# A change to a kernel

A Trainium2 kernel in raw Bass. Each change is traced through the code before it is run; then its result is given, and at the end why.

## The inputs

From the reference program:

~~~python
D_MODEL = 1024
BATCH = 1
SEQ = 512
DEPTH = 1
SB_HEADS = 8
SB_HEAD_DIM = 128
SB_WIDTH = SB_HEADS * SB_HEAD_DIM
SB_BLOCK = 128
GDN_HEADS = 8
GDN_HEAD_DIM = 128
GDN_WIDTH = GDN_HEADS * GDN_HEAD_DIM
GDN_CONV = 4
GDN_CHUNK = 64
PEER_HEADS = 8
PEER_N_KEYS = 128
PEER_N_EXPERTS = PEER_N_KEYS * PEER_N_KEYS
PEER_D_KEY = 256
PEER_HALF = PEER_D_KEY // 2
PEER_TOPK = 16
PEER_TOKEN_BLOCK = 128
IN_WIDTH = 3 * SB_WIDTH + 3 * GDN_WIDTH + GDN_WIDTH + 2 * GDN_HEADS + 2 * D_MODEL
EPS = 1e-6
N_MIXERS = 2
N_A_LAYERS = (DEPTH + N_MIXERS - 1) // N_MIXERS
N_B_LAYERS = DEPTH // N_MIXERS
A_HEADS = D_MODEL // 128
A_HEAD_DIM = 128
A_V_DIM = 128
Q_RANK = 256
KV_RANK = 256
IDX_HEADS = 8
IDX_DIM = 64
TOPK_MAX = 256
Q_BLOCK = 128
A_IN = Q_RANK + KV_RANK + IDX_DIM + IDX_HEADS
NUM_BUCKETS = 32
MAX_DISTANCE = 128
G_HEADS = 4
G_KD = D_MODEL // 2
G_VD = D_MODEL
G_DK = G_KD // G_HEADS
G_DV = G_VD // G_HEADS
G_RANK = 16
GATE_TAU = 16.0
CHUNK = 64
D_FF = 2816
CONV_WIDTH = 3
def setup_inputs(seed=0):
    out = dict(first_inputs(seed))
    for name, value in second_inputs(seed + 1).items():
        if name != "x":
            out[name + "_2"] = value
    return out
def setup_inputs(seed=0):
    import zlib
    import numpy as np
    out = dict(_drawn_inputs(seed))
    spreads = {}
    factors = {'sb_q_norm_w': 5.517,
     'sb_k_norm_w': 5.589,
     'gdn_out_norm_w': 3.811,
     'ffn_norm_w': 2.732,
     'rel_bias_2': 3.404,
     'a_g_cq_2': 3.614,
     'a_g_ckv_2': 3.582,
     'g_mix_2': 2.726,
     'f_conv_b_2': 7.211,
     'g_ffn_2': 3.005}
    for name, (base, spread) in spreads.items():
        noise = np.random.default_rng([zlib.crc32(name.encode()), seed]).standard_normal(out[name].shape)
        drawn = base * np.exp(spread * noise) if base else spread * noise
        out[name] = __import__('jax').numpy.asarray(drawn.astype(out[name].dtype))
    for name, factor in factors.items():
        out[name] = (out[name] * factor).astype(out[name].dtype)
    return out
~~~

## The kernel

This version passes the check below. Parts that the changes do not touch are left out, as marked.

~~~python
import numpy as np
import concourse.bass as bass
from concourse import mybir
from contextlib import ExitStack
F32 = mybir.dt.float32
F32R = mybir.dt.float32r
U32 = mybir.dt.uint32
ALU = mybir.AluOpType
ACT = mybir.ActivationFunctionType
AX = mybir.AxisListType
P = 128
S = 512
NT = S // P
D = 1024
KT = D // P
CH = 2048
# ... lines 17 to 30 left out
        self.sem, self.by, self.n, self.at, self.total = sem, by, 0, {}, 0
        Steps.every.append(self)
    def up(self, *key):
        self.n += self.by
        self.at[key] = self.n
        return self.sem, self.by
    def of(self, *key):
        return self.sem, self.at.get(key, 1) if Steps.counting else self.at[key]
    def end(self):
        return self.sem, self.total
class Ring:
    every = []
    def __init__(self, banks):
        self.banks, self.gone = banks, {}
        self.again()
        Ring.every.append(self)
    def again(self):
        self.n, self.holds, self.before, self.place = 0, {}, {}, {}
    def take(self, *key):
        i = self.n % len(self.banks)
        self.n += 1
        self.before[key], self.holds[i], self.place[key] = self.holds.get(i), key, self.banks[i]
        return self.banks[i]
    def bank(self, *key):
        return self.place[key]
    def out(self, steps, *key):
        got = steps.up(*key)
        self.gone[key] = (steps.sem, steps.n)
        return got
    def empty(self, *key):
        was = self.gone.get(self.before[key])
        return [was] if was else []
class Dry:
    def wait_ge(self, sem, value):
        pass
    def then_inc(self, sem, by):
        return self
# ... lines 68 to 72 left out
class Weights:
    def __init__(self, new, name, places, width=CH):
        self.places, self.items, self.parts, self.free = places, [], [], {}
# ... lines 76 to 80 left out
    def plan(self, *items):
        for kind, src, n in items:
            if kind == "parts":
                self.parts.append(len(self.items))
            self.items.append((kind, src, n))
        return self
    def tile(self, k):
        return self.raw[:, k % self.places, 0:self.items[k][2]]
    def dest(self, k):
        src, dst = self.items[k][1], self.tile(k)
        return dst.rearrange("p (a b) -> p a b", a=src.shape[1]) if len(src.shape) == 3 else dst
    def low(self, k):
        return self.lo_pool if k >= self.pool_from else self.lo_done
    def landed(self, k):
        return self.land[k % self.places].of(k)
    def pair(self, k):
        return [self.hl[self.parts.index(k) % 2][:, q, 0:self.items[k][2]] for q in range(2)]
    def used(self, k, steps, *key):
        self.free[k] = (steps, key)
# ... lines 100 to 105 left out
class New:
# ... lines 107 to 113 left out
    def sb(self, s, shape, dt=F32, scope=None):
        return (scope or self.scope).enter_context(self.nc.sbuf_tensor(self.name(s), shape, dt))
    def steps(self, stage):
        return [Steps(self.sem(f"{stage}_{q}_done")) for q in ("pe", "act", "dve", "pool")]
    def lands(self, s):
        return Steps(self.sem(s), 16)
def r32(ap):
    return ap.bitcast(F32)
def build(nc, a):
    ctx = ExitStack()
    new = New(nc, ctx)
    bank = ctx.enter_context(nc.psum_tensor("bank", [P, 8, 512], F32))
    banks = [bank[:, i, :] for i in range(8)]
# ... lines 127 to 131 left out
    x1 = new.sb("x1", [P, NT, D])
# ... lines 133 to 139 left out
    VO = a["vec_at"]
    vcol = lambda n, i=0, w=1: vec[:, VO[n] + i:VO[n] + i + w]
    blk = lambda t: slice(t * P, (t + 1) * P)
# ... lines 143 to 145 left out
    def fetch(e, W, k):
        if k >= len(W.items):
            return
        if k >= W.places:
            old = k - W.places
            e.wait_ge(*(W.low(old).of(old) if W.items[old][0] == "parts" else W.use_done(old)))
        e.dma_start(W.dest(k), W.items[k][1]).then_inc(*W.land[k % W.places].up(k))
    def split_hi(e, W, k):
        if k < len(W.items) and W.items[k][0] == "parts":
            e.wait_ge(*W.landed(k))
            if W.before(k) is not None:
                e.wait_ge(*W.use_done(W.before(k)))
            e.activation(W.pair(k)[0], W.tile(k), ACT.Copy).then_inc(*W.hi_done.up(k))
    def split_lo(e, W, k):
        if k < len(W.items) and W.items[k][0] == "parts":
            hi, lo = W.pair(k)
            e.wait_ge(*W.hi_done.of(k))
            e.tensor_tensor(lo, W.tile(k), r32(hi), ALU.subtract).then_inc(*W.low(k).up(k))
    def three(e, out, l, r, start, stop):
        e.matmul(out, l[0], r[0], start=start, stop=False)
        e.matmul(out, l[0], r[1], start=False, stop=False)
        return e.matmul(out, l[1], r[0], start=False, stop=stop)
    def proj_T(e, out, W, k, f):
        hi, lo = (x.rearrange("p (k f) -> p k f", k=KT) for x in W.pair(k))
        for kt in range(KT):
            i = three(e, out, (hi[:, kt, blk(f)], lo[:, kt, blk(f)]), (HH[:, kt, :], HL[:, kt, :]),
                      kt == 0, kt == KT - 1)
        return i
    def proj_rows(e, out, W, k, tb):
        hi, lo = (x.rearrange("p (k f) -> p k f", k=KT) for x in W.pair(k))
        for kt in range(KT):
# ... lines 177 to 179 left out
    def whole_T(e, out, w, f, src):
        for k in range(8):
            i = e.matmul(out, w[:, k, blk(f)], src(k), start=k == 0, stop=k == 7)
        return i
    def square_x(e, A, xs, tb):
        e.activation(xs[tb], x1[:, tb, :], ACT.Square, accum_out=small[:, tb:tb + 1]).then_inc(*A.up("ss", tb))
    def var_x(e, A, V, t0, n):
        e.wait_ge(*A.of("ss", t0 + n - 1))
        e.tensor_scalar(small[:, 4 + t0:4 + t0 + n], small[:, t0:t0 + n], 1.0 / D, EPS, ALU.mult,
                        ALU.add).then_inc(*V.up("var", t0))
    def root_x(e, A, V, t0, n):
        e.wait_ge(*V.of("var", t0))
        e.activation(small[:, 4 + t0:4 + t0 + n], small[:, 4 + t0:4 + t0 + n], ACT.Sqrt).then_inc(*A.up("root", t0))
    def scale_x(e, A, V, xs, t0, n):
        e.wait_ge(*A.of("root", t0))
        e.reciprocal(small[:, 4 + t0:4 + t0 + n], small[:, 4 + t0:4 + t0 + n]).then_inc(*V.up("rstd", t0))
        e.wait_ge(*V.of("rstd", t0))
        for tb in range(t0, t0 + n):
            e.tensor_scalar(xs[tb], x1[:, tb, :], small[:, 4 + tb:5 + tb], None,
                            ALU.mult).then_inc(*V.up("xs", tb))
    def turn_x(e, T, V, R, xs):
        for kt in range(KT):
            b = R.take("x", kt)
            for s in R.empty("x", kt):
                e.wait_ge(*s)
            for tb in range(NT):
                if kt == 0:
                    e.wait_ge(*V.of("xs", tb))
                i = e.transpose(b[:, blk(tb)], xs[tb][:, blk(kt)], ident)
            i.then_inc(*T.up("x", kt))
    def high_x(e, T, A, R, scale_of):
        for kt in range(KT):
            e.wait_ge(*T.of("x", kt))
            e.activation(HH[:, kt, :], R.bank("x", kt)[:, :], ACT.Copy,
                         scale=scale_of(kt)).then_inc(*A.up("hi", kt))
    def low_x(e, A, V, R, scale_of):
        for kt in range(KT):
            e.wait_ge(*A.of("hi", kt))
            e.scalar_tensor_tensor(out=HL[:, kt, :], in0=R.bank("x", kt)[:, :], scalar=scale_of(kt),
                                   in1=r32(HH[:, kt, :]), op0=ALU.mult,
                                   op1=ALU.subtract).then_inc(*R.out(V, "x", kt))
    def shifted_x(e, T, A, V, R, tmps, scale_of, bias_of):
        for kt in range(KT):
            e.wait_ge(*T.of("x", kt))
            if kt >= 2:
                e.wait_ge(*V.of("lo", kt - 2))
            e.activation(tmps[kt % 2], R.bank("x", kt)[:, :], ACT.Identity, scale=scale_of(kt),
                         bias=bias_of(kt)).then_inc(*R.out(A, "x", kt))
    def split_x(e, A, V, tmps):
        for kt in range(KT):
            e.wait_ge(*A.of("x", kt))
            e.tensor_copy(HH[:, kt, :], tmps[kt % 2]).then_inc(*V.up("hi", kt))
            e.wait_ge(*V.of("hi", kt))
            e.tensor_tensor(HL[:, kt, :], tmps[kt % 2], r32(HH[:, kt, :]),
                            ALU.subtract).then_inc(*V.up("lo", kt))
    def all_done(e, *stage):
        for steps in stage:
            if steps.total:
                e.wait_ge(*steps.end())
    mix = ExitStack()
    new.scope = mix
    W = Weights(new, "w", 3)
    W.hl = [new.sb(f"whl{i}", [P, 2, CH], F32R) for i in range(2)]
    for p in range(4):
# ... lines 244 to 253 stand in the diff
    R1 = Ring(banks)
    with ExitStack() as ph:
        xn = new.sb("xn", [P, NT, D], scope=ph)
        xs1 = [xn[:, tb, :] for tb in range(NT)]
    def sp_norm1(e):
        for tb in range(NT):
            e.dma_start(x1[:, tb, :], a["x"][0, blk(tb), :]).then_inc(*x_land[tb].up("x"))
        e.dma_start(cst[:, :, :], a["consts"]).then_inc(*c_land.up("c"))
        e.dma_start(vec[:, 0:a["vecs"].shape[1]], a["vecs"]).then_inc(*v_land.up("v"))
        for k in range(3):
            fetch(e, W, k)
    def act_norm1(e):
        T, A, V, G = N1
        for tb in range(NT):
            e.wait_ge(*x_land[tb].of("x"))
            square_x(e, A, xs1, tb)
        root_x(e, A, V, 0, NT)
        e.wait_ge(*v_land.of("v"))
        high_x(e, T, A, R1, lambda kt: vcol("mix_norm_w", kt))
    def dve_norm1(e):
        T, A, V, G = N1
# ... lines 275 to 280 left out
        T, A, V, G = N1
# ... lines 282 to 286 left out
    cin = [new.sb(f"cin{i}", [P, S + 3]) for i in range(2)]
    qkv = [[new.sb(f"gq{i}", [P, S]) for i in range(8)]]
    GP = new.steps("gdn_proj")
    def pe_gdn_proj(e, R, g, seg):
        T, A, V, G = GP
        if seg < 8:
            k = 12 + 4 * g + seg // 2
            if seg % 2 == 0:
                e.wait_ge(*W.low(k).of(k))
# ... lines 296 to 298 left out
            proj_T(e, b[:, :], W, k, seg % 2).then_inc(*T.up("gp", g, seg))
            if seg % 2:
                W.used(k, T, "gp", g, seg)
        if seg in (11, 13):
            for f in range(2):
# ... lines 304 to 308 left out
                e.matmul(b[:, :], ones, cin[f][:, 3:], start=True, stop=True).then_inc(*T.up("gn", g, i))
    def act_gdn_proj(e, R, g, seg):
        T, A, V, G = GP
        Q = qkv[g % 2]
        if seg < 8:
# ... lines 314 to 316 left out
            if seg >= 6:
                if g >= 2:
                    e.wait_ge(*GH[2].of("og", 2 * (g - 2) + seg % 2))
                e.activation(Q[seg][:, :], R.bank("gp", g, seg)[:, :], ACT.Copy).then_inc(*R.out(A, "gp", g, seg))
            else:
# ... lines 322 to 327 left out
                e.activation(cin[seg % 2][:, 3:], R.bank("gp", g, seg)[:, :],
                             ACT.Copy).then_inc(*R.out(A, "gp", g, seg))
# ... lines 330 to 333 left out
        if seg in (10, 12):
            for f in range(2):
# ... lines 336 to 338 left out
                e.activation(cin[f][:, 3:], Q[i][:, :], ACT.Square).then_inc(*A.up("sq", g, i))
        if seg in (11, 13):
            e.preload_act_table_set(LN_SET)
            for f in range(2):
# ... lines 343 to 347 left out
                e.activation(cin[f][:, 3:], cin[f][:, 3:], ACT.Exp, scale=-0.5).then_inc(*A.up("rs", g, i))
    def dve_gdn_proj(e, R, g, seg):
        T, A, V, G = GP
# ... lines 351 to 353 left out
        if seg < 6:
            c, at = cin[seg % 2], ((seg // 2) * 8 + g * 2 + seg % 2) * 4
            if g >= 2:
                e.wait_ge(*GH[2].of("og", 2 * (g - 2) + seg % 2))
# ... lines 358 to 361 left out
            e.scalar_tensor_tensor(out=Q[seg][:, :], in0=c[:, 1:S + 1], scalar=vcol("conv", at + 1),
                                   in1=Q[seg][:, :], op0=ALU.mult, op1=ALU.add).then_inc(*V.up("cv1", g, seg))
# ... lines 364 to 379 left out
    SB = new.steps("sb")
# ... lines 381 to 386 left out
        new.scope = ph
# ... lines 388 to 400 left out
    new.scope = mix
    def pe_sb_norm(e, pair, wi):
        T, A, V, G = SB
# ... lines 404 to 409 left out
        T, A, V, G = SB
# ... lines 411 to 417 left out
        T, A, V, G = SB
# ... lines 419 to 424 left out
    def pe_sb_proj(e, pair, seg):
        T, A, V, G = SB
# ... lines 427 to 438 left out
        elif seg < 6:
# ... lines 440 to 445 left out
            for i in range(2):
                last = proj_rows(e, b[:, i * 256:(i + 1) * 256], W, k, 2 * half + i)
# ... lines 448 to 453 left out
        T, A, V, G = SB
# ... lines 455 to 489 left out
        T, A, V, G = SB
# ... lines 491 to 523 left out
        T, A, V, G = SB
# ... lines 525 to 544 left out
        T, A, V, G = SB
# ... lines 546 to 561 left out
        T, A, V, G = SB
# ... lines 563 to 575 left out
        T, A, V, G = SB
# ... lines 577 to 580 left out
        T, A, V, G = SB
# ... lines 582 to 605 left out
        T, A, V, G = SB
# ... lines 607 to 627 left out
        T, A, V, G = SB
# ... lines 629 to 661 left out
        for pair in range(4):
# ... lines 663 to 676 left out
        for pair in range(4):
# ... lines 678 to 688 left out
        T, A, V, G = GP
# ... lines 690 to 693 left out
        for pair in range(4):
# ... lines 695 to 705 left out
        for pair in range(4):
# ... lines 707 to 716 left out
        for pair in range(4):
# ... lines 718 to 724 left out
    GH = new.steps("gdn")
# ... lines 726 to 729 left out
    o_gd = new.sb("o_gd", [P, 8, S])
    with ExitStack() as ph:
        new.scope = ph
# ... lines 733 to 736 left out
    new.scope = mix
# ... lines 738 to 740 left out
        T, A, V, G = GH
# ... lines 742 to 860 left out
        T, A, V, G = GH
# ... lines 862 to 892 left out
    def dve_gdn_head(e, h, seg):
        T, A, V, G = GH
# ... lines 895 to 922 left out
        if 3 <= seg < 3 + 2 * LV:
# ... lines 924 to 930 left out
            else:
                if l < LV - 1:
                    e.wait_ge(*T.of("x", h, l))
                    e.tensor_tensor(B["X"][:, :, :], B["X"][:, :, :], in4(R3.bank("x", h, l)),
                                    ALU.subtract).then_inc(*R3.out(V, "x", h, l))
                e.wait_ge(*T.of("xt", h, l))
                e.tensor_tensor(B["XT"][:, :, :], B["XT"][:, :, :], in4(R3.bank("xt", h, l)),
                                ALU.subtract).then_inc(*R3.out(V, "xt", h, l))
        if 16 <= seg < 24:
            tb, second = divmod(seg - 16, 2)
            s, vn = St[f], B["L"][:, tb, :]
            if tb and not second:
                e.wait_ge(*T.of("sv", h, tb))
                e.tensor_tensor(vn, vn, R3.bank("sv", h, tb)[:, 0:P], ALU.subtract).then_inc(*R3.out(V, "sv", h, tb))
            if second and tb < NT - 1:
# ... lines 946 to 949 left out
                else:
                    e.scalar_tensor_tensor(out=s[:, :], in0=s[:, :], scalar=B["EG"][:, tb, P - 1:P], in1=b[:, 0:P],
                                           op0=ALU.mult, op1=ALU.add).then_inc(*R3.out(V, "ss", h, tb))
        if seg == 24:
# ... lines 954 to 959 left out
            e.tensor_tensor(o, o, head_q(h)[3][:, :], ALU.mult).then_inc(*V.up("og", h))
    def pool_gdn_head(e, h, seg):
        T, A, V, G = GH
# ... lines 963 to 969 left out
        if seg == 1:
# ... lines 971 to 973 left out
            e.tensor_tensor(B["X"][:, :, :], B["X"][:, :, :], cb("ident"), ALU.add).then_inc(*G.up("X", h))
# ... lines 975 to 977 left out
            e.tensor_tensor(B["XT"][:, :, :], B["XT"][:, :, :], cb("ident"), ALU.add).then_inc(*G.up("XT", h))
# ... lines 979 to 1003 left out
                dve_gdn_head(e, 2 * g + 1, seg)
                if g < 3:
                    dve_gdn_proj(e, R3, g + 1, seg)
    def pool_gdn(e):
        all_done(e, *SB[0:4], *os_land)
        for g in range(4):
            for seg in range(3):
                pool_gdn_head(e, 2 * g, seg)
                pool_gdn_head(e, 2 * g + 1, seg)
    def sp_gdn(e):
        for g in range(1, 4):
            for seg in range(8):
# ... lines 1016 to 1095 stand in the diff
            e.wait_ge(*A.of("cond"))
        e.wait_ge(*aw_land[m % 3].of(m))
        e.scalar_tensor_tensor(out=xn2[:, m % 3, :], in0=xn2[:, m % 3, :], scalar=1.0, in1=cond, op0=ALU.mult,
                               op1=ALU.mult, accum_out=modT[:, m:m + 1]).then_inc(*V.up("mod", m))
    def sp_mod(e, m):
        if m < 48:
            if m >= 3:
                e.wait_ge(*MG[2].of("mod", m - 3))
            e.dma_start(xn2[:, m % 3, :], a["ada_rows"][m]).then_inc(*aw_land[m % 3].up(m))
# ... lines 1105 to 1123 stand in the diff
        for i, (sc, g) in enumerate(((8, "g_mix"), (32, "g_ffn"))):
# ... lines 1125 to 1152 stand in the diff
            fetch(e, W, 30 + 2 * s)
            fetch(e, W, 31 + 2 * s)
# ... lines 1155 to 1162 stand in the diff
    adram = a["act_scratch"]
    exps = ExitStack()
    new.scope = exps
    DT = 3 * P
    ur = new.sb("ur", [P, 3, D])
    uhl = [new.sb(f"uhl{i}", [P, 2, D], F32R) for i in range(3)]
    ag = [new.sb(f"ag{i}", [P, DT]) for i in range(3)]
    u_land = [new.lands("u_land") for _ in range(3)]
    ag_saved = [new.lands("ag_saved") for _ in range(3)]
    ag_land = [new.lands("ag_land") for _ in range(3)]
    UP = new.steps("up")
    stored = [j for j in range(P) if j % 4 != 3]
# ... lines 1175 to 1179 left out
    def sp_u(e, n):
        if n < P:
            if n >= 3:
                e.wait_ge(*u_low(n - 3).of("lo", n - 3))
            e.dma_start(ur[:, n % 3, :], a["peer_u"][turn[n]]).then_inc(*u_land[n % 3].up(n))
    def act_u_hi(e, n):
        T, A, V, G = UP
        if n < P:
# ... lines 1188 to 1190 left out
            e.activation(uhl[n % 3][:, 0, :], ur[:, n % 3, :], ACT.Copy).then_inc(*A.up("hi", n))
    def u_lo(e, n):
        T, A, V, G = UP
        if n < P:
            e.wait_ge(*A.of("hi", n))
            e.tensor_tensor(uhl[n % 3][:, 1, :], ur[:, n % 3, :], r32(uhl[n % 3][:, 0, :]),
                            ALU.subtract).then_inc(*u_low(n).up("lo", n))
    def pe_up(e, R, n):
        T, A, V, G = UP
        hi, lo = uhl[n % 3][:, 0, :], uhl[n % 3][:, 1, :]
# ... lines 1201 to 1203 left out
        e.wait_ge(*u_low(n).of("lo", n))
        for kt in range(KT):
# ... lines 1206 to 1209 left out
        T, A, V, G = UP
# ... lines 1211 to 1219 left out
        T, A, V, G = UP
# ... lines 1221 to 1247 left out
        T, A, V, G = GA
# ... lines 1249 to 1255 left out
    def dve_sums(e, t):
        T, A, V, G = GA
# ... lines 1258 to 1263 left out
        for n in (2 * t, 2 * t + 1):
            e.wait_ge(*(V.of("ax0", t) if n % 2 else V.of("w", t)))
            e.scalar_tensor_tensor(out=x, in0=gs[:, n % 4, D:2 * D], scalar=ga[:, n:n + 1],
                                   in1=x, op0=ALU.mult,
                                   op1=ALU.add).then_inc(*(V.up("ax", t) if n % 2 else V.up("ax0", t)))
# ... lines 1269 to 1273 left out
        T, A, V, G = GA
# ... lines 1275 to 1283 left out
        new.scope = ph
# ... lines 1285 to 1301 left out
    new.scope = exps
# ... lines 1303 to 1310 left out
        T, A, V, G = Q
# ... lines 1312 to 1319 left out
        T, A, V, G = Q
# ... lines 1321 to 1330 left out
    def pe_route(e):
        T, A, V, G = Q
# ... lines 1333 to 1345 left out
        for tb in range(3):
# ... lines 1347 to 1349 left out
            for i in range(3):
                last = e.transpose(b[:, blk(i)], e16[:, i, tb, :, :].rearrange("p a b -> p (a b)"), ident)
            last.then_inc(*T.up("eT", tb))
    def act_queries(e, c):
        T, A, V, G = Q
# ... lines 1355 to 1360 left out
        T, A, V, G = Q
# ... lines 1362 to 1368 left out
        T, A, V, G = Q
# ... lines 1370 to 1405 left out
        for tb in range(3):
# ... lines 1407 to 1426 left out
        T, A, V, G = Q
# ... lines 1428 to 1446 left out
            e.tensor_scalar(cc[:, 0, :, :], ii[:, :, :], 4, None, ALU.logical_shift_right).then_inc(*V.up("hi", c))
            e.tensor_scalar(cc[:, 1, :, :], ii[:, :, :], 15, None, ALU.bitwise_and).then_inc(*V.up("lo", c))
# ... lines 1449 to 1476 left out
    def pool_route(e):
        T, A, V, G = Q
# ... lines 1479 to 1483 left out
        for c in range(8):
            k = c % 2
            lo = lambda n: u_lo(e, 8 * c + n)
# ... lines 1487 to 1550 left out
        new.scope = ph
# ... lines 1552 to 1555 left out
    new.scope = exps
# ... lines 1557 to 1565 left out
        T, A, V, G = GT
# ... lines 1567 to 1577 left out
        T, A, V, G = GT
# ... lines 1579 to 1588 left out
        T, A, V, G = GT
# ... lines 1590 to 1605 left out
        T, A, V, G = GT
# ... lines 1607 to 1625 left out
        T, A, V, G = GT
# ... lines 1627 to 1643 left out
        T, A, V, G = GT
# ... lines 1645 to 1660 left out
        new.scope = ph
# ... lines 1662 to 1665 left out
    new.scope = exps
# ... lines 1667 to 1685 left out
    def pe_experts(e):
        T, A, V, G = DN
# ... lines 1688 to 1690 left out
        for j in range(P):
# ... lines 1692 to 1696 left out
            for tb in range(3):
                for dh in range(2):
                    dl = slice(dh * 512, dh * 512 + 512)
# ... lines 1700 to 1707 left out
        T, A, V, G = DN
# ... lines 1709 to 1721 left out
        for tb in (3, 0, 1, 2):
# ... lines 1723 to 1726 left out
    def dve_experts(e):
        T, A, V, G = DN
# ... lines 1729 to 1755 left out
        for tb in range(3):
            e.wait_ge(*T.of("sum", tb))
            for dh in range(2):
                xv = x1[:, tb, dh * 512:dh * 512 + 512]
# ... lines 1760 to 1769 left out
        T, A, V, G = DN
# ... lines 1771 to 1787 left out
    new.scope = ffn
# ... lines 1789 to 1801 left out
    new.scope = ph6
# ... lines 1803 to 1812 left out
    with ExitStack() as ph:
        new.scope = ph
        WI = Weights(new, "wi", 3).plan(("parts", a["a_w_in"][0], CH), ("parts", a["a_w_in"][1], CH),
# ... lines 1816 to 1825 left out
    def pe_dsa_in(e):
        T, A, V, G = DS
# ... lines 1828 to 1835 left out
        for c, (c0, n) in enumerate(IN_COLS):
            e.wait_ge(*WI.low(c).of(c))
            for t2 in range(2):
# ... lines 1839 to 1841 left out
                for i in range(2):
                    last = proj_rows(e, b[:, i * 256:i * 256 + n], WI, c, 2 * t2 + i)
# ... lines 1844 to 1850 left out
        for kt in range(2):
# ... lines 1852 to 1868 left out
        for tb in range(NT):
            i = e.transpose(b[:, blk(tb)], kd[:, tb, :, :].rearrange("p a b -> p (a b)"), ident)
        i.then_inc(*T.up("ki"))
    def act_dsa_in(e):
        T, A, V, G = DS
        all_done(e, *DN, *GA)
        for i in range(4):
            e.wait_ge(*T.of("gt", i))
            e.activation(gtr[:, i // 2, (i % 2) * 512:(i % 2 + 1) * 512], R8.bank("gt", i)[:, :],
                         ACT.Copy).then_inc(*R8.out(A, "gt", i))
        split_hi(e, WI, 0)
        for c, (c0, n) in enumerate(IN_COLS):
            split_hi(e, WI, c + 1)
            for t2 in range(2):
                e.wait_ge(*T.of("in", c, t2))
                e.activation(crow[:, 2 * t2:2 * t2 + 2, c0:c0 + n], in2(R8.bank("in", c, t2))[:, :, 0:n],
                             ACT.Copy).then_inc(*R8.out(A, "in", c, t2))
# ... lines 1886 to 1895 left out
        e.activation(hb[:, :], R8.bank("rel")[0:8, 0:384], ACT.Copy).then_inc(*R8.out(A, "rel"))
        for kt in range(2):
            e.wait_ge(*T.of("cq", kt))
            e.activation(cqT[:, kt, :], R8.bank("cq", kt)[:, :], ACT.Copy,
                         scale=vcol("a_g_cq", kt)).then_inc(*R8.out(A, "cq", kt))
            e.wait_ge(*T.of("ck", kt))
            e.activation(ckT[:, kt, :], R8.bank("ck", kt)[:, :], ACT.Copy).then_inc(*R8.out(A, "ck", kt))
        e.wait_ge(*T.of("ki"))
        e.activation(kiT[:, :], R8.bank("ki")[:, :], ACT.Copy).then_inc(*R8.out(A, "ki"))
    def dve_dsa_in(e):
        T, A, V, G = DS
# ... lines 1907 to 1913 left out
        for c in range(3):
            split_lo(e, WI, c + 1)
            if c < 2:
                e.wait_ge(*A.of("sq", c, NT - 1))
                e.tensor_scalar(ssq[:, c, :], ssq[:, c, :], 1.0 / 256, EPS, ALU.mult, ALU.add).then_inc(*V.up("var", c))
# ... lines 1919 to 1932 left out
    def sp_dsa_in(e):
        T, A, V, G = DS
# ... lines 1935 to 1940 left out
        for k in range(4):
            fetch(e, W3, k)
# ... lines 1943 to 1946 left out
        for dl in range(2):
            e.dma_start(hank[:, :, dl, :], bass.AP(tensor=bs.tensor, offset=P * dl, ap=[[1, P], [384, 8], [1, P]])
                        ).then_inc(*hk_land.up("hk", dl))
    DX = new.steps("dsa2")
    R9 = Ring(banks)
    moff = [0, 128, 384, 768]
    mw = [128, 256, 384, 512]
    qi = new.sb("qi", [P, 4, S], scope=ph6)
    ql = new.sb("ql", [P, 4, S], scope=ph6)
    rl = [new.sb(f"rl{i}", [P, S], scope=ph6) for i in range(3)]
    m8 = new.sb("m8", [P, NT, 8], scope=ph6)
    LN = [dict(PT=new.sb("PT", [P, NT, S], scope=ph6), lm=[new.sb("lm", [P, S], scope=ph6) for _ in range(2)],
               ol=new.sb("ol", [P, 2, S], scope=ph6), bm=[new.sb("bm", [P, 256], scope=ph6) for _ in range(2)],
               st=new.sb("st", [P, 4, NT], scope=ph6)) for _ in range(2)]
# ... lines 1961 to 1966 stand in the diff
    def pe_dsa_head(e, h, seg):
        T, A, V, G = DX
        r = LN[h % 2]
        if seg < 2 * NT:
            tb, second = (seg + 1) // 2, (seg % 2 == 0 and seg > 0)
        if seg in (0, 1, 3, 5):
            tb = (seg + 1) // 2
            N = mw[tb]
            b = R9.take("sc", h, tb)
            for s in R9.empty("sc", h, tb):
                e.wait_ge(*s)
            e.wait_ge(*A.of("ql", h, 1))
# ... lines 1979 to 2000 left out
        if seg == 10:
# ... lines 2002 to 2004 left out
            e.wait_ge(*W3.landed(W_UV))
# ... lines 2006 to 2009 left out
    def act_dsa_head(e, h, seg):
        T, A, V, G = DX
# ... lines 2012 to 2019 left out
        if seg in (2, 4, 6, 7):
# ... lines 2021 to 2024 left out
            e.activation(r["PT"][:, 0:tb + 1, blk(tb)], R9.bank("pt", h, tb)[:, 0:mw[tb]].rearrange(
                "p (a c) -> p a c", c=P), ACT.Copy).then_inc(*R9.out(A, "pt", h, tb))
        if seg in (8, 9):
            e.wait_ge(*T.of("ol", h, seg - 8))
            e.activation(r["ol"][:, seg - 8, :], R9.bank("ol", h, seg - 8)[:, :],
                         ACT.Copy).then_inc(*R9.out(A, "ol", h, seg - 8))
        if seg == 10:
            e.wait_ge(*T.of("ov", h))
            e.activation(oT[:, h, :], R9.bank("ov", h)[:, :], ACT.Copy).then_inc(*R9.out(A, "ov", h))
    def dve_dsa_head(e, h, seg):
        T, A, V, G = DX
# ... lines 2036 to 2066 left out
        T, A, V, G = DX
# ... lines 2068 to 2077 left out
    def pe_dsa(e):
        T, A, V, G = DX
# ... lines 2080 to 2090 left out
        for tb in range(1, NT):
# ... lines 2092 to 2129 left out
        for pair in range(4):
# ... lines 2131 to 2134 left out
        for h2 in range(2):
            for c in range(4):
# ... lines 2137 to 2143 left out
                for i in range(2):
                    for k in range(8):
                        last = e.matmul(b[:, i * 256:(i + 1) * 256], oT[:, k, blk(2 * h2 + i)],
                                        rows8(W3.tile(W_O + c))[:, k, :], start=k == 0, stop=k == 7)
# ... lines 2148 to 2152 left out
        T, A, V, G = DX
# ... lines 2154 to 2158 left out
        for tb in range(1, NT):
# ... lines 2160 to 2181 left out
        for pair in range(4):
# ... lines 2183 to 2185 left out
        for h2 in range(2):
# ... lines 2187 to 2192 left out
        T, A, V, G = DX
        all_done(e, *DS, hk_land)
        n = 0
        for tb in range(1, NT):
# ... lines 2197 to 2221 left out
        for pair in range(4):
# ... lines 2223 to 2225 left out
        for h2 in range(2):
# ... lines 2227 to 2233 left out
                e.tensor_tensor(tm, in2(R9.bank("wo", h2, c)), gtr[:, 0, c * 256:(c + 1) * 256].unsqueeze(1)
                                .broadcast_to([P, 2, 256]), ALU.mult).then_inc(*R9.out(V, "wo", h2, c))
# ... lines 2236 to 2238 left out
    def pool_dsa(e):
        T, A, V, G = DX
        all_done(e, *DS, hk_land)
        for tb in range(1, NT):
# ... lines 2243 to 2251 left out
        for pair in range(4):
# ... lines 2253 to 2255 left out
        for h2 in range(2):
            for c in range(4):
                xv = x1[:, 2 * h2:2 * h2 + 2, c * 256:(c + 1) * 256]
                tm = LN[0]["lm"][c % 2][:, :].rearrange("p (a c) -> p a c", a=2)
                e.wait_ge(*V.of("wo", h2, c))
                e.tensor_tensor(xv, xv, tm, ALU.add).then_inc(*G.up("wo", h2, c))
# ... lines 2262 to 2269 left out
        new.scope = ph
# ... lines 2271 to 2276 left out
    new.scope = ffn
# ... lines 2278 to 2284 left out
    def pe_ffn(e):
        T, A, V, G = FF
# ... lines 2287 to 2298 left out
        for c in range(NF // 2):
            k = W_OUT + c
            e.wait_ge(*W3.low(k).of(k))
            hi, lo = (x.rearrange("p (k f) -> p k f", k=2) for x in W3.pair(k))
            for tiles, tbs in down_order(c):
                for tb in tbs:
                    for dh in range(2):
                        dl = slice(dh * 512, (dh + 1) * 512)
# ... lines 2307 to 2314 left out
    def act_ffn(e):
        T, A, V, G = FF
# ... lines 2317 to 2340 left out
        for tb in range(NT):
            e.wait_ge(*V.of("x", tb))
            e.activation(xo[tb], x1[:, tb, :], ACT.Square, accum_out=small[:, tb:tb + 1]).then_inc(*A.up("ss", tb))
            root_x(e, A, V, tb, 1)
    def dve_ffn(e):
        T, A, V, G = FF
# ... lines 2347 to 2350 left out
        for c in range(NF // 2):
            split_lo(e, W3, W_IN + 2 * c + 1)
            for f in range(2):
# ... lines 2354 to 2360 left out
                e.scalar_tensor_tensor(out=cv[f][:, :], in0=uc[f][:, 1:S + 1], scalar=vcol("f_conv", at + 1),
                                       in1=cv[f][:, :], op0=ALU.mult, op1=ALU.add).then_inc(*V.up("conv1", c, f))
                e.wait_ge(*V.of("conv1", c, f))
                e.scalar_tensor_tensor(out=cv[f][:, :], in0=uc[f][:, 2:S + 2], scalar=vcol("f_conv", at + 2),
                                       in1=cv[f][:, :], op0=ALU.mult, op1=ALU.add).then_inc(*V.up("conv", c, f))
# ... lines 2366 to 2371 left out
        def g_lo(i):
            e.wait_ge(*A.of("g", i))
            e.tensor_tensor(ghl[i % 3][:, 1, :], gT[:, i, :], r32(ghl[i % 3][:, 0, :]),
                            ALU.subtract).then_inc(*V.up("g", i))
# ... lines 2376 to 2382 left out
        for tb in range(NT + 1):
            if tb < NT:
                e.wait_ge(*T.of("acc", NF - 1, tb))
                for dh in range(2):
                    sl = slice(dh * 512, dh * 512 + 512)
                    e.tensor_tensor(xo[tb][:, sl], acc(tb, dh)[:, :], gtr[:, 1, sl],
                                    ALU.mult).then_inc(*V.up("gated", tb, dh))
                    e.wait_ge(*V.of("gated", tb, dh))
# ... lines 2391 to 2401 left out
        T, A, V, G = FF
# ... lines 2403 to 2406 left out
        for tb in range(NT):
# ... lines 2408 to 2433 left out
    def vector_program(e):
        dve_norm1(e)
        dve_sb(e)
        dve_gdn(e)
        dve_merge(e)
        dve_route(e)
        dve_gates(e)
        dve_experts(e)
        dve_dsa_in(e)
        dve_dsa(e)
        dve_ffn(e)
    def gpsimd_program(e):
# ... lines 2446 to 2452 stand in the diff
        pool_dsa(e)
    def sync_program(e):
        sp_norm1(e)
        sp_sb(e)
        sp_gdn(e)
        sp_merge(e)
        sp_route(e)
        sp_gates(e)
        sp_experts(e)
        sp_dsa_in(e)
        sp_dsa(e)
        sp_ffn(e)
# ... lines 2465 to 2468 left out
    for steps in Steps.every:
        steps.total, steps.n = steps.n, 0
# ... lines 2471 to 2487 left out
def constants():
# ... lines 2489 to 2498 left out
    return np.ascontiguousarray(np.stack([c[n].astype(np.float32) for n in CONSTS], 1))
def buckets():
    n = np.maximum(255 - np.arange(384), 0)
    ratio = np.log(np.maximum(n, 1).astype(np.float32) / 16) / np.float32(np.log(8.0))
    large = 16 + (ratio * 16).astype(np.int32)
    b = np.where(n < 16, n, np.minimum(large, 31))
    return (np.arange(32)[:, None] == b[None, :]).astype(np.float32)
def prepare(I):
    I = {k: np.asarray(v) for k, v in I.items()}
    o = {"consts": constants(), "x": I["x"]}
    w = I["w_in"][0]
    big = np.concatenate([w[:, 0:7168], w[:, 7184:9232]], 1)
    o["w_in"] = cols(big)
# ... lines 2512 to 2519 stand in the diff
    ks = np.stack([I["peer_keys1"][0], I["peer_keys2"][0]])
    o["keys"] = np.ascontiguousarray(ks.transpose(3, 0, 1, 2).reshape(P, 2, 8 * P))
    u = I["peer_u"][0].reshape(P, P, KT, P)
    o["peer_u"] = np.ascontiguousarray(u.transpose(1, 3, 2, 0).reshape(P, P, D))
    o["peer_v"] = I["peer_v"][0].reshape(P, P, D)
    vs = [("mix_norm_w", vecT(I["mix_norm_w"][0])), ("ffn_norm_w", vecT(I["ffn_norm_w"][0])),
          ("sb_q_norm_w", vecT(I["sb_q_norm_w"][0])), ("sb_k_norm_w", vecT(I["sb_k_norm_w"][0])),
          ("gdn_out_norm_w", vecT(I["gdn_out_norm_w"][0])),
          ("conv", I["gdn_conv_w"][0].reshape(4, 24, P).transpose(2, 1, 0).reshape(P, 96))]
    vs += [("ada_b", vecT(I["ada_b_2"][0])), ("g_mix", vecT(I["g_mix_2"][0])),
           ("g_ffn", vecT(I["g_ffn_2"][0])), ("a_g_cq", vecT(I["a_g_cq_2"][0]))]
    fc = np.concatenate([I["f_conv_w_2"][0], I["f_conv_b_2"]], 0)
    vs.append(("f_conv", fc.reshape(4, 22, P).transpose(2, 1, 0).reshape(P, 88)))
    o["ada_rows"] = np.ascontiguousarray(I["ada_w_2"][0].T.reshape(48, P, D))
    o["c_b"] = np.ascontiguousarray(np.broadcast_to(I["c_2"][0], (P, D)))
    wi = I["a_w_in_2"][0]
# ... lines 2536 to 2554 left out
def kernel(**inputs):
# ... lines 2556 to 2565 left out
    a["o_scratch"] = nc.dram_tensor("o_scratch", (8, P, S), F32, kind="Internal").ap()
# ... lines 2567 to 2571 left out
~~~

## The check

Each version is built for the chip and then run in the instruction-level simulator with its race detector on. The run must end, and the outputs must be finite and agree with the reference within bounds. A version can fail by a data race, a semaphore race, a deadlock, NaN or inf, wrong values, a read of memory that it has not written, or a refusal by the build. The simulator fills memory that was never written with NaN and refuses most reads of bytes that still belong to an earlier tile. The race detector takes semaphore waits and drains, with what follows from them, as order. Queue order serves between TensorE's matmuls and transposes, except in the row-tile case below; on another engine it does not order a compute instruction's write after an earlier compute instruction's read, whatever the distance. It also counts as data races, when nothing orders them, two engines on one PSUM bank and 32-partition quadrant, reads included; two matmuls from different row tiles of one tiling mode into one bank and quadrant; and two Pool instructions in which different Q7 cores both read or both write the same 16 partitions, the cores being counted from each operand's start partition. A wait on an engine's compute instruction covers its earlier compute instructions. Most reads of SBUF or PSUM bytes last written under another tensor's name are refused, padding included.

## Change 1, to the kernel above

~~~diff
--- before.py
+++ after.py
@@ -244,10 +244,10 @@
         W.plan(*[("parts", a["w_in"][b + p], CH) for b in (0, 4, 8)])
     for p in range(4):
         W.plan(*[("parts", a["w_in"][b + p], CH) for b in (12, 16, 20, 24)])
-    for c in range(4):
-        for b, n in ((28, "w_branch_sb"), (32, "w_branch_gdn")):
-            W.plan(("parts", a["w_in"][b + c], CH), ("whole", a[n][c], CH))
-    W.plan(*[("whole", a["w_out"][c], CH) for c in range(3)])
+    for b, n in ((28, "w_branch_sb"), (32, "w_branch_gdn")):
+        for c in range(4):
+            W.plan(("parts", a["w_in"][b + c], CH), ("parts", a[n][c], CH))
+    W.plan(*[("parts", a["w_out"][c], CH) for c in range(4)])
     x_land = [new.lands("x_land") for _ in range(NT)]
     c_land, v_land = new.lands("consts_land"), new.lands("vecs_land")
     N1 = new.steps("norm1")
@@ -1016,80 +1016,108 @@
                 sp_gdn_proj(e, g, seg)
     MG = new.steps("merge")
     R4 = Ring(banks)
+    R4x = Ring(banks)
     o_land = new.lands("o_land")
-    wo_land = new.lands("wo_land")
+    cond_land = new.lands("cond_land")
+    aw_land = [new.lands("aw_land") for _ in range(3)]
     o_sb = qkv[0]
     with ExitStack() as ph:
         new.scope = ph
-        mg = new.sb("mg", [P, 8, S])
+        hl8 = [new.sb(f"hl8{i}", [P, 8, S], F32R) for i in range(2)]
         gt = [new.sb(f"gt{i}", [P, S]) for i in range(4)]
-        yt = [new.sb(f"yt{i}", [P, S]) for i in range(4)]
         xn2 = new.sb("xn2", [P, NT, D])
         xs2 = [xn2[:, tb, :] for tb in range(NT)]
-    cond, cond_land = xn2[:, 3, :], new.lands("cond_land")
-    aw_land = [new.lands("aw_land") for _ in range(3)]
     new.scope = mix
-    wo3 = o_gd[:, 0:4, :].rearrange("p a b -> p (a b)")
-    rows8 = lambda w: w.rearrange("p (k f) -> p k f", k=8)
-    def wo_tile(c):
-        return rows8(W.tile(44 + c) if c < 3 else wo3)
+    yt = [cin[f][:, 0:S] for f in range(2)]
+    cond = xn2[:, 3, :]
+    W_OUT1 = 44
+    total = lambda tb, dh: banks[tb * 2 + dh]
+    mg = [o_sb[i][:, :] for i in range(8)]
+    whole = [mg, [o_gd[:, j, :] for j in range(8)], mg]
+    two_parts = lambda j: [x[:, j, :] for x in hl8]
+    def act_high(e, n, j):
+        e.activation(hl8[0][:, j, :], whole[n][j], ACT.Copy).then_inc(*MG[1].up("high", n, j))
+    def dve_low(e, n, j):
+        T, A, V, G = MG
+        e.wait_ge(*A.of("high", n, j))
+        if n and j == 0:
+            e.wait_ge(*T.of("y", 4 * n - 1, 1))
+        e.tensor_tensor(hl8[1][:, j, :], whole[n][j], r32(hl8[0][:, j, :]), ALU.subtract).then_inc(*V.up("low", n, j))
     def pe_merge(e):
         T, A, V, G = MG
         all_done(e, *GH)
-        for c in range(4):
-            for br in range(2):
-                k = 28 + 4 * c + 2 * br
-                e.wait_ge(*W.low(k).of(k))
-                for f in range(2):
-                    b = R4.take("g", c, 2 * br + f)
-                    for s in R4.empty("g", c, 2 * br + f):
-                        e.wait_ge(*s)
-                    proj_T(e, b[:, :], W, k, f).then_inc(*T.up("g", c, 2 * br + f))
-                W.used(k, T, "g", c, 2 * br + 1)
-                e.wait_ge(*W.landed(k + 1))
-                e.wait_ge(*o_land.of("o", 7))
-                for f in range(2):
-                    i = 2 * br + f
-                    b = R4.take("y", c, i)
-                    for s in R4.empty("y", c, i):
-                        e.wait_ge(*s)
-                    whole_T(e, b[:, :], rows8(W.tile(k + 1)), f,
-                            lambda j: (o_gd[:, j, :] if br else o_sb[j][:, :])).then_inc(*T.up("y", c, i))
-                W.used(k + 1, T, "y", c, 2 * br + 1)
-        e.wait_ge(*G.of("mg", 3, 1))
-        for h2 in range(2):
-            for c in range(4):
-                b = R4.take("wo", h2, c)
-                for s in R4.empty("wo", h2, c):
-                    e.wait_ge(*s)
-                if h2 == 0:
-                    e.wait_ge(*(W.landed(44 + c) if c < 3 else wo_land.of("wo3")))
-                for i in range(2):
-                    for k in range(8):
-                        last = e.matmul(b[:, i * 256:(i + 1) * 256], mg[:, k, blk(2 * h2 + i)], wo_tile(c)[:, k, :],
-                                        start=k == 0, stop=k == 7)
-                last.then_inc(*T.up("wo", h2, c))
-        turn_x(e, T, V, R4, xs2)
+        for s in range(8):
+            br, kg = s // 4, 28 + 2 * s
+            e.wait_ge(*W.low(kg).of(kg))
+            for f in range(2):
+                b = R4.take("g", s, f)
+                for x in R4.empty("g", s, f):
+                    e.wait_ge(*x)
+                proj_T(e, b[:, :], W, kg, f).then_inc(*T.up("g", s, f))
+            W.used(kg, T, "g", s, 1)
+            e.wait_ge(*W.low(kg + 1).of(kg + 1))
+            e.wait_ge(*V.of("low", br, 7))
+            hi, lo = (x.rearrange("p (k f) -> p k f", k=KT) for x in W.pair(kg + 1))
+            for f in range(2):
+                b = R4.take("y", s, f)
+                for x in R4.empty("y", s, f):
+                    e.wait_ge(*x)
+                for j in range(KT):
+                    i = three(e, b[:, :], (hi[:, j, blk(f)], lo[:, j, blk(f)]), two_parts(j), j == 0, j == KT - 1)
+                i.then_inc(*T.up("y", s, f))
+            W.used(kg + 1, T, "y", s, 1)
+        e.wait_ge(*V.of("y", 7, 1))
+        for m in range(4):
+            k = W_OUT1 + m
+            e.wait_ge(*W.low(k).of(k))
+            e.wait_ge(*V.of("low", 2, 2 * m + 1))
+            hi, lo = (x.rearrange("p (k f) -> p k f", k=2) for x in W.pair(k))
+            for tb in range(NT):
+                for dh in range(2):
+                    dl = slice(dh * 512, dh * 512 + 512)
+                    for i in range(2):
+                        kt = 2 * m + i
+                        n = three(e, total(tb, dh)[:, :], [x[:, blk(tb)] for x in two_parts(kt)],
+                                  (hi[:, i, dl], lo[:, i, dl]), kt == 0, kt == KT - 1)
+                if m == 3:
+                    n.then_inc(*T.up("wo", 3, tb))
+            if m < 3:
+                n.then_inc(*T.up("wo", m, 3))
+            W.used(k, T, "wo", m, 3)
+        turn_x(e, T, V, R4x, xs2)
     def act_merge(e):
         T, A, V, G = MG
         all_done(e, *GH)
+        split_hi(e, W, 29)
+        e.wait_ge(*o_land.of("o", 7))
+        for j in range(8):
+            act_high(e, 0, j)
         e.wait_ge(*cond_land.of("c"))
         e.activation(cond, cond, ACT.Silu).then_inc(*A.up("cond"))
-        for c in range(4):
-            for br in range(2):
-                for f in range(2):
-                    i = 2 * br + f
-                    e.wait_ge(*T.of("g", c, i))
-                    if c:
-                        e.wait_ge(*V.of("y", c - 1, i))
-                    e.activation(gt[i][:, :], R4.bank("g", c, i)[:, :], ACT.Sigmoid).then_inc(*R4.out(A, "g", c, i))
-                split_hi(e, W, 28 + 4 * c + 2 * br + 2)
-        for h2 in range(2):
-            e.wait_ge(*V.of("wo", h2, 3))
-            for tb in (2 * h2, 2 * h2 + 1):
-                square_x(e, A, xs2, tb)
-            root_x(e, A, V, 2 * h2, 2)
-        high_x(e, T, A, R4, lambda kt: vcol("ffn_norm_w", kt))
+        for s in range(8):
+            for f in range(2):
+                e.wait_ge(*T.of("g", s, f))
+                if s >= 2:
+                    e.wait_ge(*V.of("y", s - 2, f))
+                e.activation(gt[2 * (s % 2) + f][:, :], R4.bank("g", s, f)[:, :],
+                             ACT.Sigmoid).then_inc(*R4.out(A, "g", s, f))
+            split_hi(e, W, 28 + 2 * s + 2)
+            split_hi(e, W, 28 + 2 * s + 3)
+            if s == 3:
+                e.wait_ge(*T.of("y", 3, 1))
+                for j in range(8):
+                    act_high(e, 1, j)
+        e.wait_ge(*T.of("y", 7, 1))
+        for j in range(8):
+            e.wait_ge(*V.of("mg", j))
+            act_high(e, 2, j)
+        split_hi(e, W, W_OUT1 + 2)
+        split_hi(e, W, W_OUT1 + 3)
+        for tb in range(NT):
+            e.wait_ge(*V.of("x", tb))
+            square_x(e, A, xs2, tb)
+            root_x(e, A, V, tb, 1)
+        high_x(e, T, A, R4x, lambda kt: vcol("ffn_norm_w", kt))
     def dve_mod(e, m):
         T, A, V, G = MG
         if m == 0:
@@ -1105,19 +1133,34 @@
     def dve_merge(e):
         T, A, V, G = MG
         all_done(e, *GH)
-        for c in range(4):
-            for br in range(2):
-                split_lo(e, W, 28 + 4 * c + 2 * br + 2)
-                for f in range(2):
-                    i = 2 * br + f
-                    if c:
-                        e.wait_ge(*G.of("mg", c - 1, f))
-                    e.wait_ge(*A.of("g", c, i))
-                    e.wait_ge(*T.of("y", c, i))
-                    e.tensor_tensor(yt[i][:, :], gt[i][:, :], R4.bank("y", c, i)[:, :],
-                                    ALU.mult).then_inc(*R4.out(V, "y", c, i))
-                for m in range(6 * (2 * c + br), 6 * (2 * c + br) + 6):
-                    dve_mod(e, m)
+        split_lo(e, W, 29)
+        for j in range(8):
+            dve_low(e, 0, j)
+        for s in range(8):
+            br, c = divmod(s, 4)
+            split_lo(e, W, 28 + 2 * s + 2)
+            for m in range(6 * s, 6 * s + 3):
+                dve_mod(e, m)
+            for f in range(2):
+                g, y, dst = gt[2 * (s % 2) + f][:, :], R4.bank("y", s, f)[:, :], mg[2 * c + f]
+                e.wait_ge(*A.of("g", s, f))
+                e.wait_ge(*T.of("y", s, f))
+                e.tensor_tensor(yt[f] if br else dst, g, y, ALU.mult).then_inc(*R4.out(V, "y", s, f))
+                if br:
+                    e.wait_ge(*V.of("y", s, f))
+                    e.tensor_tensor(dst, dst, yt[f], ALU.add).then_inc(*V.up("mg", 2 * c + f))
+            split_lo(e, W, 28 + 2 * s + 3)
+            if s == 3:
+                for j in range(8):
+                    dve_low(e, 1, j)
+            for m in range(6 * s + 3, 6 * s + 6 if s < 7 else 6 * s + 3):
+                dve_mod(e, m)
+        for j in range(8):
+            dve_low(e, 2, j)
+        split_lo(e, W, W_OUT1 + 2)
+        split_lo(e, W, W_OUT1 + 3)
+        for m in range(45, 48):
+            dve_mod(e, m)
         e.wait_ge(*V.of("mod", 47))
         e.tensor_tensor(modT[:, :], modT[:, :], vcol("ada_b", 0, 48), ALU.add).then_inc(*V.up("modT"))
         e.wait_ge(*V.of("modT"))
@@ -1125,28 +1168,24 @@
             e.tensor_scalar(ab[:, i, :], modT[:, sc:sc + 8], 1.0, None, ALU.add).then_inc(*V.up("ab1", i))
             e.wait_ge(*V.of("ab1", i))
             e.tensor_tensor(ab[:, i, :], ab[:, i, :], vcol(g, 0, 8), ALU.mult).then_inc(*V.up("ab", i))
-        for h2 in range(2):
-            for c in range(4):
-                xv = x1[:, 2 * h2:2 * h2 + 2, c * 256:(c + 1) * 256]
-                e.wait_ge(*T.of("wo", h2, c))
-                e.tensor_tensor(xv, xv, in2(R4.bank("wo", h2, c)), ALU.add).then_inc(*R4.out(V, "wo", h2, c))
-            var_x(e, A, V, 2 * h2, 2)
-            scale_x(e, A, V, xs2, 2 * h2, 2)
-        low_x(e, A, V, R4, lambda kt: vcol("ffn_norm_w", kt))
-    def pool_merge(e):
-        T, A, V, G = MG
-        all_done(e, *GH)
-        for c in range(4):
-            for f in range(2):
-                e.wait_ge(*V.of("y", c, f))
-                e.wait_ge(*V.of("y", c, 2 + f))
-                e.tensor_tensor(mg[:, 2 * c + f, :], yt[f][:, :], yt[2 + f][:, :], ALU.add).then_inc(*G.up("mg", c, f))
+        for tb in range(NT + 1):
+            if tb < NT:
+                e.wait_ge(*T.of("wo", 3, tb))
+                for dh in range(2):
+                    xv = x1[:, tb, dh * 512:dh * 512 + 512]
+                    n = e.tensor_tensor(xv, xv, total(tb, dh)[:, :], ALU.add)
+                n.then_inc(*V.up("x", tb))
+                var_x(e, A, V, tb, 1)
+            if tb:
+                scale_x(e, A, V, xs2, tb - 1, 1)
+        low_x(e, A, V, R4x, lambda kt: vcol("ffn_norm_w", kt))
     def sp_merge(e):
         T, A, V, G = MG
+        e.wait_ge(*GH[2].of("og", 5))
+        for h in range(8):
+            e.dma_start(o_sb[h][:, :], a["o_scratch"][h]).then_inc(*o_land.up("o", h))
         all_done(e, *GH)
         e.dma_start(cond, a["c_b"]).then_inc(*cond_land.up("c"))
-        for h in range(8):
-            e.dma_start(o_sb[h][:, :], a["o_scratch"][h]).then_inc(*o_land.up("o", h))
         for m in range(3):
             sp_mod(e, m)
         for s in range(8):
@@ -1155,8 +1194,7 @@
             for m in range(6 * s + 3, 6 * s + 9):
                 sp_mod(e, m)
         fetch(e, W, 46)
-        e.wait_ge(*T.of("y", 3, 3))
-        e.dma_start(wo3, a["w_out"][3]).then_inc(*wo_land.up("wo3"))
+        fetch(e, W, 47)
     mix.close()
     ffn = ExitStack()
     new.scope = ffn
@@ -1961,6 +1999,7 @@
     QL = [[oT[:, h, :] for h in range(8)], [qi[:, h, :] for h in range(4)] + [ql[:, h, :] for h in range(4)]]
     xs6 = [LN[i]["PT"][:, 2 * j:2 * j + 2, :].rearrange("p a b -> p (a b)") for i in range(2) for j in range(2)]
     tmps6 = [LN[i]["ol"][:, 0, :] for i in range(2)]
+    rows8 = lambda w: w.rearrange("p (k f) -> p k f", k=8)
     W_QI, W_UQ, W_UK, W_UV, W_O = 0, 1, 2, 3, 4
     far_of = lambda tb: mw[tb] - min(mw[tb], 256)
     HSEG = 2 * NT + 4
@@ -2446,7 +2485,6 @@
         e.wait_ge(*c_land.of("c"))
         pool_sb(e)
         pool_gdn(e)
-        pool_merge(e)
         pool_route(e)
         pool_gates(e)
         pool_experts(e)
@@ -2512,8 +2550,9 @@
     o["w_ba"] = np.ascontiguousarray(w[:, 7168:7184].reshape(KT, P, 16).transpose(1, 0, 2))
     o["a_log_b"] = np.ascontiguousarray(np.broadcast_to(I["gdn_a_log"], (P, 8)))
     o["dt_b"] = np.ascontiguousarray(np.broadcast_to(I["gdn_dt_bias"], (P, 8)))
-    for n in ("w_branch_sb", "w_branch_gdn", "w_out"):
+    for n in ("w_branch_sb", "w_branch_gdn"):
         o[n] = cols(I[n][0])
+    o["w_out"] = np.ascontiguousarray(I["w_out"][0].reshape(4, 2, P, D).transpose(0, 2, 1, 3).reshape(4, P, CH))
     o["peer_w_q"] = cols(I["peer_w_q"][0], P)
     o["uv"] = np.concatenate([I["peer_u"][0], I["peer_v"][0]], 1)
     o["ffn_norm_b"] = np.ascontiguousarray(np.broadcast_to(I["ffn_norm_w"][0], (P, D)))
~~~

### Trace

1. The hunks in order.
   - Plan: items 28..43 become all "parts", sb pairs first and gdn pairs after; 44..47 are four "parts" of `w_out`.
   - Setup: new ring `R4x` on the same 8 banks. `hl8` is two F32R [P,8,S] tiles (32 KiB), replacing `mg` (16 KiB) and four `yt` (8 KiB). `yt` now views `cin`, and `mg` views `qkv[0]`.
   - `pe_merge`, `act_merge`, `dve_merge`: eight steps s with split weights and split activations, then `wo` accumulated over m in all 8 banks, then a norm per token block.
   - `pool_merge` is removed.
   - `sp_merge`: the o_scratch loads move ahead of `all_done(e, *GH)`; `wo3` becomes `fetch(e, W, 47)`.
   - `rows8` is moved, and `w_out` is relaid in `prepare`.

2. Does the plan agree with the layout? Items 0..27 are unchanged, so s=0 uses 28/29, s=4 uses 36/37 and s=7 uses 42/43. The `w_out` relayout puts row 256m+128i+p at [m][p, i*1024+d]. PE views it with `k=2` and uses kt = 2m+i, so it matches.

3. Do the fetches and splits go in circles?
   - SP's loop s fetches 30+2s and 31+2s; these wait for the low parts of 27+2s and 28+2s.
   - At s=0 ACT splits 29, then 30 (after g(0,1)) and 31 (after y(0,1)). DVE does lo 29, 30, then 31 after its y products.
   - At s=3, lo 37 precedes `dve_low(1, j)`, and PE at s=4 waits for both.
   - At s=7 items 44 and 45 are split. Item 46 waits for `wo` 0 and item 47 for `wo` 1, which PE reaches with 44 and 45.
   - `sp_mod(44)` needs mod 41, done at the end of s=6; `sp_mod(47)` needs mod 44, done in s=7. No circle appears here. The first split of 28 sits in lines left out.

4. Is the early load into `o_sb` ordered? It waits for `GH[2].of("og", 5)`. Groups g=0 and 2 use `qkv[0]`, and the projection code's own reuse guard is "og" of the group before last. The o_scratch stores precede `pool_gdn`, which waits for `os_land`, and DVE's heads depend on Pool's X. `o_land.of("o", 7)` is 8×16 = 128, which only all eight loads can reach.

5. Does `mg` overwrite `o_sb` too soon? At s=0 DVE writes `mg[0]` after `T.of("y", 0, 0)`. PE issued that after `V.of("low", 0, 7)`, so both the ACT and DVE reads have ended.

6. `yt[f]` is rewritten on DVE after the add of the previous s has read it. The s=4 wait for `V.of("y", 4, 1)` covers the add mg(0), and at s=5 the wait for y(5,0) covers mg(1) before `yt[1]` is written. Closed by `e.wait_ge(*V.of("y", s, f))`.

7. `hl8` reuse: ACT waits for `T.of("y", 3, 1)` and later `T.of("y", 7, 1)`, and `dve_low` waits for the same at j==0. Closed.

8. PSUM: `e.wait_ge(*V.of("y", 7, 1))` clears every R4 reader, since each y product also waited for its g sigmoid. The eight `wo` groups have a bank each, so their first matmuls clear no other group's bits; the Trainium skill's PSUM page puts the clear at one bank × the quadrants written. `R4x` has no empty waits, but transposes into bank 0 follow xs(0), after DVE read `total(0, 0)`, and the other banks follow xs(3).

9. Now the values behind the waits of the tail. ACT does `e.wait_ge(*V.of("x", tb))` for tb 0..3, meant for DVE's `n.then_inc(*V.up("x", tb))`. Which value does the key ("x", tb) hold? `up` does `self.at[key] = self.n`, so a second `up` of one key replaces the first.

10. Is the key raised again on this V? `low_x(e, A, V, R4x, ...)` ends with `.then_inc(*R.out(V, "x", kt))`, and `out` calls `steps.up(*key)` with ("x", kt) for kt 0..7. V is MG[2] in both places. For kt 0..3 the entry is overwritten with the tick of `low_x`.

11. Could emission order rescue it? Programs are run once for counting; after that `steps.total, steps.n = steps.n, 0` resets n. `at` keeps its last entries unless an unseen line clears it. If ACT is emitted before DVE in the real pass, `of` gives the counting pass's final entry, the `low_x` one. If DVE is emitted first, its complete program has again ended on `low_x`. Both give the late tick.

12. Run it. ACT at tb=0 waits for MG[2] to reach the tick of `low_x` kt=0, before `square_x(0)`. DVE adds x(0), then `var_x(0)` waits for `A.of("ss", 0)`, which only `square_x(0)` raises. DVE's `low_x` lies behind that wait. PE stands in `turn_x` at `V.of("xs", 0)`, also behind it. No other engine raises MG[2].

13. Did the replaced code have this clash? Its wait was `V.of("wo", h2, 3)`, a key `low_x` never raises. The printed `act_ffn` also waits for ("x", tb), but on FF; whether a `low_x` runs on FF lies in lines left out and has no bearing here.

14. Remaining places: `V.of("xs", tb)`, "var", "ss" and "root" are raised once per tb. `T.up("x", kt)` belongs to T alone. With no Pool ups left, MG[3].total is 0 and `all_done` skips it. The `hl8` growth is 8 KiB net; the total cannot be formed from what is printed.

15. Forecast: the weight splits, the reuse of `o_sb` and `cin`, and the banks hold. The duplicated key ("x", 0..3) makes ACT wait for a DVE instruction that itself needs ACT's square. That circle is certain on every schedule, so the run should stop in the merge tail as a deadlock.

Verdict before the run: it deadlocks (chance of passing: 4 in 100).

### Result

The version deadlocked.

~~~text
DeadlockException: Deadlock detected!
simulate(): machine quiescent with 64 timeline(s) still parked — deadlock:
  core 0 I-15586: parked on SemWait { wait: SyncWait { sync_type: semaphore, id: 133, ant_name: Some("merge_dve_done_116"), wait_mode: sem_ge_imm, wait_value: Some(118), wait_reg: None }, receive_overhead_ns: 8 }
  core 0 I-19621: parked on SemWait { wait: SyncWait { sync_type: semaphore, id: 132, ant_name: Some("merge_act_done_115"), wait_mode: sem_ge_imm, wait_value: Some(42), wait_reg: None }, receive_overhead_ns: 7 }
[cut]
~~~

## Why change 1 failed

Another version passed the same check. Against the failing version:

~~~diff
--- before.py
+++ after.py
@@ -1114,7 +1114,7 @@
         split_hi(e, W, W_OUT1 + 2)
         split_hi(e, W, W_OUT1 + 3)
         for tb in range(NT):
-            e.wait_ge(*V.of("x", tb))
+            e.wait_ge(*V.of("row", tb))
             square_x(e, A, xs2, tb)
             root_x(e, A, V, tb, 1)
         high_x(e, T, A, R4x, lambda kt: vcol("ffn_norm_w", kt))
@@ -1174,7 +1174,7 @@
                 for dh in range(2):
                     xv = x1[:, tb, dh * 512:dh * 512 + 512]
                     n = e.tensor_tensor(xv, xv, total(tb, dh)[:, :], ALU.add)
-                n.then_inc(*V.up("x", tb))
+                n.then_inc(*V.up("row", tb))
                 var_x(e, A, V, tb, 1)
             if tb:
                 scale_x(e, A, V, xs2, tb - 1, 1)
~~~

`up` stores `self.at[key] = self.n`, so raising a key twice moves its wait to the later count. ACT's `e.wait_ge(*V.of("x", tb))` was meant for DVE's `n.then_inc(*V.up("x", tb))`, but `low_x` on the same V raises ("x", kt) for kt 0 to 7.

The merge DVE counts are low 24, mod 48, y 16, mg 8, modT 1 and ab1/ab 4, in all 101. So x(0) is 102. The four token blocks end at 117, and `low_x` kt=0 is 118, the value in the message.

On ACT the counts are high 8, cond 1, sigmoid 16, high 8 and high 8, in all 41, so "ss" 0 is 42, which the other parked instruction awaits (likely `var_x`).

ACT therefore needs 118 before `square_x(0)`. DVE, after 102, needs 42 before it can go on, and `low_x` lies behind that. This is a circle.

The rule comes from the code's `up` and `of`; the two wait values confirm it. The repair renames both the wait and the increment to "row", so tb 0 waits for 102. It cures the circle. A chip (not run) would hang too, because the emitted waits themselves are unsatisfiable; the Trainium skill's hang page lists unsatisfiable semaphore waits as a cause.

The trace in hindsight. The forecast was right. Steps 9 and 10 decided it, by setting `self.at[key] = self.n` against `low_x`'s ("x", kt); step 12 followed it to the circle between ACT and DVE.

Step 11 rested on left-out lines about the counting pass and the emission order. The printed 118 settles that doubt, since it is the count of `low_x` kt=0. Step 4's group placement and Pool dependence, and step 3's first split of 28, also lean on left-out lines. The passing version keeps that code, so the check accepts it there.

To carry over. Where a change adds a wait on a named step whose name is stored by last write, search every helper on the same stage's counter for that name with overlapping indices, then compare the resulting count with the instruction meant.
